# A change to a kernel

A Trainium2 kernel in raw Bass. Each change is traced through the code before it is run; then its result is given, and at the end why.

## The inputs

From the reference program:

~~~python
D_MODEL = 1024
BATCH = 1
SEQ = 512
DEPTH = 2
DEC_BATCH = 8
DEC_SEQ = 8
PAST_LEN = 1024
PAGE_SIZE = 128
N_A = DEPTH // 2
N_B = DEPTH - N_A
DN_HEADS = 6
DN_DK = 128
DN_DV = 128
DN_CONV = 4
DN_CHUNK = 64
DN_QKV = DN_HEADS * (2 * DN_DK + DN_DV)
DN_WIDTH = DN_HEADS * DN_DV
SB_HEADS = 12
SB_DH = 64
SB_WIDTH = SB_HEADS * SB_DH
SB_BIAS_INIT = -9.0
Q_BLOCK = 128
N_MEM = 256
MEM_HEADS = 4
MEM_DH = 64
MEM_WIDTH = MEM_HEADS * MEM_DH
D_FF = 2816
FFN_CONV = 3
EPS = 1e-6
A_DN_COLS = DN_QKV + DN_WIDTH + 2 * DN_HEADS
A_IN_COLS = A_DN_COLS + MEM_WIDTH
A_MIX = DN_WIDTH + MEM_WIDTH
B_IN_COLS = SB_WIDTH + MEM_WIDTH
B_MIX = SB_WIDTH + MEM_WIDTH
kernel_name = "yoco_deltanet_stickbreaking_decoder_step"
~~~

The reference program's inputs, by name, type and shape:

~~~text
x_prompt: float32 [1, 512, 1024]
x_sample: float32 [8, 8, 1024]
mem_prompt: float32 [1, 256, 1024]
cache_k: float32 [80, 128, 12, 64]
cache_v: float32 [80, 128, 12, 64]
page_table: int32 [8, 8]
cache_mem_k: float32 [2, 8, 256, 4, 64]
cache_mem_v: float32 [2, 8, 256, 4, 64]
state_dn: float32 [1, 8, 6, 128, 128]
state_dn_conv: float32 [1, 8, 3, 2304]
state_ffn_conv: float32 [2, 8, 2, 5632]
norm_mix_pre: float32 [2, 1024]
norm_mix_post: float32 [2, 1024]
norm_ffn_pre: float32 [2, 1024]
norm_ffn_post: float32 [2, 1024]
w_in_a: float32 [1, 1024, 3340]
w_out_a: float32 [1, 1024, 1024]
dn_conv_w: float32 [1, 4, 2304]
dn_a_log: float32 [1, 6]
dn_dt_bias: float32 [1, 6]
dn_o_gain: float32 [1, 128]
kv_norm: float32 [1024]
w_kv: float32 [1024, 1536]
w_in_b: float32 [1, 1024, 1024]
w_out_b: float32 [1, 1024, 1024]
sb_bias: float32 [1, 12]
mem_norm: float32 [2, 1024]
w_mem_kv: float32 [2, 1024, 512]
ffn_w_up: float32 [2, 1024, 5632]
ffn_conv_w: float32 [2, 3, 5632]
ffn_conv_b: float32 [2, 5632]
ffn_w_down: float32 [2, 2816, 1024]
~~~

## The kernel

This version passes the check below. Parts that the changes do not touch are left out, as marked.

~~~python
from contextlib import ExitStack
import numpy as np
import concourse.bass as bass
from concourse import mybir
from concourse.alu_op_type import AluOpType as ALU
ACT = mybir.ActivationFunctionType
F32 = mybir.dt.float32
F32R = mybir.dt.float32r
I32 = mybir.dt.int32
AX_X = mybir.AxisListType.X
P = 128
D_MODEL = 1024
KD = D_MODEL // P
SEQ = 512
DEC_B, DEC_T = 8, 8
NS = DEC_B * DEC_T
NT = SEQ + NS
HALF = NT // 2
DN_H = 6
QKV = 3 * DN_H
DN_TAPS, FF_TAPS = 4, 3
FF = 2816 // P
SB_H, DH = 12, 64
SBC = SB_H * DH // P
MEMC = 2
N_MEM = 256
PAGES = 8
NC = PAGES + 1
QC = 2 * DEC_T
ZW = PAGES * P + NS
SLOT = KD * P
# ... lines 32 to 35 left out
NCH = SEQ // P
KVR = SBC * NT + NCH * SBC * P + SBC * P
ARENA = (QKV + DN_H + 2 * KD) * NT + KVR
CH = ARENA // NT
LEVELS = 7
LEVELS_S = 3
class Steps:
    def __init__(self, sem, names):
        self.sem, self.names, self.n, self.next = sem, names, len(names), 0
    def mark(self, name):
        assert self.names[self.next % self.n] == name, (name, self.names[self.next % self.n])
        self.next += 1
# ... lines 48 to 53 stand in the diff
    f = lambda m: m.astype(np.float32)
    neg = lambda m: np.where(m, 0.0, NEG).astype(np.float32)
    levels = [f((s >> (l + 1) == t >> (l + 1)) & (((t >> l) & 1) == 1) & (((s >> l) & 1) == 0))
              for l in range(LEVELS)]
    common = np.concatenate([np.ones((P, P), np.float32), f(s == t)], 1)
    dn = np.concatenate(levels + [f(s <= t), neg(s <= t), f(same8 & (s <= t)), neg(same8 & (s <= t)), f(same8)], 1)
    b, col = np.arange(DEC_B)[None, :, None], np.arange(NS)[None, None, :]
    new = neg((col // DEC_T == b) & (col % DEC_T < s[:, :, None] % DEC_T)).reshape(P, -1)
    sb = np.concatenate([f(s >= t), neg(s < t), np.zeros((P, SEQ - P), np.float32), new], 1)
    return common, dn, sb
UNIT_PLAN = [("mem0", 4), ("mem1", 4), ("in_a", QKV + DN_H + MEMC), ("out_a", KD), ("up0", 2 * FF), ("down0", 3 * KD),
             ("v", SBC), ("k", SBC), ("in_b", SBC + MEMC), ("out_b", KD), ("up1", 2 * FF), ("down1", 3 * KD)]
UNITS = dict(UNIT_PLAN)
# ... lines 67 to 82 left out
def build(nc, d):
    with ExitStack() as ctx:
# ... lines 85 to 88 left out
        PB = ctx.enter_context(nc.psum_tensor("PB", [P, 8, 512], F32))
        hT = sb("hT", P, KD, NT)
        at = nc.sbuf_base
        arena = sb("arena", P, ARENA)
        BIG, MIX, XN = (QKV + DN_H), (QKV + DN_H) + KD, (QKV + DN_H) + 2 * KD
        big = arena[:, 0:BIG * NT]
        allv = arena[:, 0:CH * NT].rearrange("p (c n) -> p c n", n=NT)
        mixT, xnT = allv[:, BIG:MIX, :], allv[:, MIX:XN, :]
# ... lines 97 to 99 left out
        membuf = sb("membuf", P, 4 * SLOT)
# ... lines 101 to 116 left out
        sbias = sb("sbias", P, 2)
        biash = sb("biash", P, SB_H)
        pages = sb("pages", 1, DEC_B * PAGES, dt=I32)
        ones, ident = common[:, 0:P], common[:, P:2 * P]
# ... lines 121 to 124 left out
        strict8 = pconst[:, P + SEQ:P + SEQ + DEC_B * NS]
# ... lines 126 to 140 left out
        onec = small[:, 32:33]
# ... lines 142 to 148 left out
        kvT = kvr[:, 0:SBC * NT].rearrange("p (c n) -> p c n", c=SBC)
        o = SBC * NT
        vtok = kvr[:, o:o + NCH * SBC * P].rearrange("p (t n) -> p t n", t=NCH)
# ... lines 152 to 165 left out
        kv_stored, mkv_stored, queries = sem("kv_stored"), sem("mkv_stored"), sem("queries")
# ... lines 167 to 169 left out
        def store(eng, out, src):
            eng.dma_start(out, src).then_inc(stored, 16)
# ... lines 172 to 185 left out
        xflat = xnT[:, :, :].rearrange("p c n -> p (c n)")
# ... lines 187 to 208 left out
        def steps(prefix, table):
            return {e: Steps(sem(f"{prefix}_{e}"), names.split()) for e, names in table.items()}
# ... lines 211 to 263 left out
        def act_stats(act, name, src, n=NT, after=None):
            j = stat[name] - 1
            for k in range(KD):
                if j * KD + k >= 2:
                    act.wait_ge(sq_summed, j * KD + k - 1)
                if after:
                    act.wait_ge(hid, HID[after] - KD + k + 1)
                nc.scalar.activation(sq[:, k % 2, 0:n], src[:, k, 0:n], ACT.Square).then_inc(sq_ready, 1)
            act.wait_ge(sq_summed, (j + 1) * KD)
            before = {"mem": 0, "mix_pre0": applied["mem1"], "mix_post1": applied["mix_pre1"]}
# ... lines 274 to 281 left out
        def dve_apply(dve, stat_name, name, src, dst, n=NT):
# ... lines 283 to 290 left out
        def dve_residual(dve, name):
            src = downv if name.startswith("ffn") else outv
# ... lines 293 to 334 left out
        def pe_split(pe, name):
            u0, s0 = UNIT0[name], SPLIT0[name]
# ... lines 337 to 343 left out
        def pe_down(pe, name):
            u0, s0 = UNIT0[name], SPLIT0[name]
# ... lines 346 to 357 left out
        def pe_plain(pe, name, x, n=NT, swap=False, count=2, first=0):
            u0 = UNIT0[name] + first
            def unit(i, k):
# ... lines 361 to 367 left out
                else:
                    for t in range(-(-n // P)):
                        m = min(P, n - t * P)
                        dst = PB[0:m, k, t * P:(t + 1) * P] if t < 4 else PB[0:m, 2 + k, 0:P]
# ... lines 372 to 382 left out
        def act_evac(act, name, place, count, first=0, scale=1.0, func=ACT.Copy, split=True, split_end=True):
            u0 = UNIT0[name] + first
            def turn(i, ahead):
                for k in range(2):
                    act.wait_ge(unit_done, 2 * i + (u0 + k + 1))
                    for dst, src in place(i, k):
                        last = nc.scalar.activation(dst, src, func, scale=scale)
                    last.then_inc(evacuated, 1)
                    if ahead:
                        act_hi(act, name, i, k, first + 2)
# ... lines 393 to 400 left out
        def row(a, c, lo=0, hi=NT):
            if isinstance(c, int):
                return a[:, c, lo:hi]
            return a[:, bass.ds(c, 1), lo:hi].rearrange("p a n -> p (a n)")
# ... lines 405 to 407 left out
        def act_down(act, name):
            u0 = UNIT0[name]
            def turn(i, end):
                for m in range(2):
                    for third in range(3):
                        w = 3 * m + third
                        act.wait_ge(unit_done, 6 * i + (u0 + w + 1))
                        if third == 2:
                            for b in range(2):
                                last = nc.scalar.activation(row(downv, 2 * i + m, b * HALF, (b + 1) * HALF),
                                                            PB[:, 2 * b + m, 0:HALF], ACT.Copy)
                            last.then_inc(evacuated, 3)
                        if not (end and w >= 4):
                            act_hi(act, name, 3 * i, w % 2, w // 2 * 2 + 2)
# ... lines 422 to 427 left out
        def act_conv(act, name, taps, units):
            pad, u0, cb = taps - 1, UNIT0[name], conv_base[name]
            with act.Fori(0, units // 2) as i:
                for k in range(2):
# ... lines 432 to 443 left out
                    elif k == 0:
                        act.wait_ge(conv_done, 2 * i + (cb + k + 3))
                        act.wait_ge(y_ready, i + (cb // 2 + 1))
                        nc.scalar.activation(gate, acc[:, k, :], ACT.Gelu_apprx_tanh,
                                             bias=scalar_of(ffw[:, int(name[-1]), :, :], 2 * i, FF_TAPS)).then_inc(gated, 1)
                    else:
                        act.sem_inc(gated, 1)
        def dve_conv(dve, name, taps, units):
            cb, u0 = conv_base[name], UNIT0[name]
            wts = dnw if name == "in_a" else ffw[:, int(name[-1]), :, :]
            base = dv.value
# ... lines 455 to 486 left out
        def pool_conv(pool, name, taps, units):
            pad, cb, u0 = taps - 1, conv_base[name], UNIT0[name]
            st = cstate[:, 0:units * DEC_B * pad].rearrange("p (c b n) -> p c b n", c=units, b=DEC_B)
# ... lines 490 to 590 left out
        def dn_pe(pe, s, c, before, levels, T, sample):
# ... lines 592 to 668 left out
            if not sample:
                for g in G:
                    wait("act", f"wt{g}")
                    for h in range(3 * g, 3 * g + 3):
                        dst = bank(2 + g)[:, h - 3 * g, :]
# ... lines 674 to 677 left out
                for g in G:
                    wait("act", f"vn{g}")
                    for h in range(3 * g, 3 * g + 3):
                        dst = bank(4 + g)[:, h - 3 * g, :]
# ... lines 682 to 690 left out
            else:
                wait("pool", "qd")
                wait("dve", "vb1")
                for h in range(DN_H):
# ... lines 695 to 699 left out
                    dst = PB[0:T, 2 + h % 2, 0:P]
# ... lines 701 to 705 left out
                    dst = bank(4 + h // 3, P, T)[:, h % 3, :]
# ... lines 707 to 775 left out
        def dn_dve(dve, s, c, before, levels, T, sample, cols, out):
# ... lines 777 to 814 left out
            for l in range(1, levels):
                for g in G:
                    if l < levels - 1:
# ... lines 818 to 820 left out
                        nc.vector.tensor_tensor(heads(Tm, g, T, T), heads(Tm, g, T, T), bank(2 + g, T, T),
                                                ALU.subtract).then_inc(S_, mark(f"x{l}_{g}"))
                    wait("pe", f"xt{l}_{g}")
                    wait("dve", f"tt0{g}" if l == 1 else f"xt{l - 1}_{g}")
                    nc.vector.tensor_tensor(heads(TT, g, T, T), heads(TT, g, T, T), bank(4 + g, T, T),
                                            ALU.subtract).then_inc(S_, mark(f"xt{l}_{g}"))
            if not sample:
                for h in range(DN_H):
                    g = h // 3
                    wait("pe", f"s{g}")
                    nc.vector.scalar_tensor_tensor(out=Sst[:, h, :], in0=Sst[:, h, :], scalar=eg[:, h, T - 1:T],
                                                   in1=bank(6 + g)[:, h % 3, :], op0=ALU.mult, op1=ALU.add).then_inc(S_, mark(f"s{h}"))
            else:
                for h in range(DN_H):
# ... lines 835 to 846 left out
                    nc.vector.tensor_tensor(S8[h % 2].rearrange("p b n -> p (b n)"), S8[h % 2].rearrange("p b n -> p (b n)"),
                                            PB[:, 6:8, :].rearrange("p a n -> p (a n)"), ALU.add).then_inc(S_, mark(f"sn{h}"))
# ... lines 849 to 887 left out
        def dn_run(eng, e, fn, extra):
            eng.sem_inc(dn_p[e].sem, dn_p[e].n)
            eng.sem_inc(dn_s[e].sem, dn_s[e].n)
# ... lines 891 to 904 left out
        def pe_mem(pe, layer):
# ... lines 906 to 908 left out
            pe.sem_inc(s["pe"].sem, s["pe"].n)
            with pe.Fori(0, NCH) as t:
                pe.wait_ge(s["pool"].sem, s["pool"].at("st", t))
# ... lines 912 to 935 left out
            pe.sem_inc(s["pe"].sem, s["pe"].n)
            pe.wait_ge(s["pool"].sem, s["pool"].at("qz"))
            for g in G:
                pe.wait_ge(sp_["act"].sem, sp_["act"].at("o", NCH - 1))
# ... lines 940 to 960 left out
        def act_mem(act, layer):
            s, ss_ = ma[layer]
            act.sem_inc(s["act"].sem, s["act"].n)
            with act.Fori(0, NCH) as t:
                act.wait_ge(s["dve"].sem, s["dve"].at("mx", t))
                act.wait_ge(s["pe"].sem, s["pe"].at("tr", t - 1))
                for h in range(4):
                    nc.scalar.activation(prob[:, h, :], PB[:, h // 2, (h % 2) * N_MEM:(h % 2 + 1) * N_MEM], ACT.Exp,
                                         bias=vmax[:, h:h + 1], accum_out=vsum[:, h:h + 1]).then_inc(
# ... lines 970 to 972 left out
                nc.scalar.activation(probT[:, :, :], PB[:, 2:4, :].rearrange("p a (x t) -> p (a x) t", t=P),
                                     ACT.Copy).then_inc(s["act"].sem, s["act"].mark("tc"))
                act.wait_ge(s["pe"].sem, s["pe"].at("av", t))
                nc.scalar.activation(mixT[:, 6:8, bass.ds(t * P, P)], PB[:, 6, 0:2 * P].rearrange("p (f t) -> p f t", f=2),
                                     ACT.Copy).then_inc(s["act"].sem, s["act"].mark("o"))
            s = ss_
            act.sem_inc(s["act"].sem, s["act"].n)
            for g in G:
# ... lines 981 to 983 left out
                nc.scalar.activation(prob[:, 0, :], PB[:, 0, 0:N_MEM], ACT.Exp, bias=vmax[:, 0:1],
                                     accum_out=vsum[:, 0:1]).then_inc(s["act"].sem, s["act"].mark("e0"))
                act.wait_ge(s["pe"].sem, s["pe"].at("tr", g))
                nc.scalar.activation(probT[:, 0:2, :], PB[:, 2, 0:2 * P].rearrange("p (x t) -> p x t", x=2),
                                     ACT.Copy).then_inc(s["act"].sem, s["act"].mark("tc"))
                act.wait_ge(s["pe"].sem, s["pe"].at("av", g))
                for e in range(2):
                    for f in range(MEMC):
                        last = nc.scalar.activation(
                            mixT[64 * e:64 * e + 64, 6 + f, SEQ + 32 * g:SEQ + 32 * g + 32].rearrange("p (b t) -> p b t", b=4),
                            PB[64 * e:64 * e + 64, 6, f * 64:(f + 1) * 64].rearrange("p (b x) -> p b x", b=4)[:, :, 8 * e:8 * e + 8],
                            ACT.Copy)
                    last.then_inc(s["act"].sem, s["act"].mark(f"o{e}"))
        def dve_mem(dve, layer):
            s, ss_ = ma[layer]
            dve.sem_inc(s["dve"].sem, s["dve"].n)
            with dve.Fori(0, NCH) as t:
# ... lines 1001 to 1010 left out
            dve.sem_inc(s["dve"].sem, s["dve"].n)
            for g in G:
# ... lines 1013 to 1015 left out
                dve.wait_ge(s["act"].sem, s["act"].at("e0", g))
# ... lines 1017 to 1020 left out
        def pool_mem(pool, layer):
            s, ss_ = ma[layer]
            pool.sem_inc(ss_["pool"].sem, ss_["pool"].n)
            for h in range(4):
                e = h % 2
                last = nc.gpsimd.tensor_copy(qmblk[64 * e:64 * e + 64, h // 2, :, 8 * h:8 * h + 8],
                                             mq[64 * e:64 * e + 64, h // 2, SEQ:NT].rearrange("p (b t) -> p b t", b=DEC_B))
            last.then_inc(ss_["pool"].sem, ss_["pool"].mark("qz"))
            pool.wait_ge(ss_["pool"].sem, ss_["pool"].at("qz"))
            pool.sem_inc(s["pool"].sem, s["pool"].n)
            with pool.Fori(0, NCH) as t:
# ... lines 1032 to 1039 stand in the diff
        sP = [sbs[:, 2560:3840], membuf[:, 0:1280]]
# ... lines 1041 to 1080 stand in the diff
            with act.Fori(0, SBC) as i:
                for e in range(2):
                    act.wait_ge(s["dve"].sem, s["dve"].at(f"m{e}", i))
                    nc.scalar.activation(sP[e], sP[e], ACT.Exp).then_inc(s["act"].sem, s["act"].mark(f"e{e}"))
                    act.wait_ge(s["act"].sem, s["act"].at(f"e{e}", i))
                    nc.scalar.activation(sP[e], sP[e], ACT.Ln, bias=onec).then_inc(s["act"].sem, s["act"].mark(f"l{e}"))
                for e in range(2):
                    act.wait_ge(s["dve"].sem, s["dve"].at(f"d{e}", i))
                    nc.scalar.activation(zP[e], zP[e], ACT.Exp).then_inc(s["act"].sem, s["act"].mark(f"w{e}"))
                act.wait_ge(s["pe"].sem, s["pe"].at("v1", i))
                nc.scalar.activation(mixT[:, bass.ds(i, 1), 0:SEQ].rearrange("p a n -> p (a n)"), PB[:, 6, :],
                                     ACT.Copy).then_inc(s["act"].sem, s["act"].mark("o"))
        def dve_sbp(dve):
            s = spr
# ... lines 1095 to 1172 stand in the diff
                for w, (f0, f1) in enumerate(SETS):
                    for c in range(NC):
                        for f in range(f0, f1):
                            g, n = f - f0, P if c < PAGES else NS
                            v = vpage[:, c, f * P:(f + 1) * P] if c < PAGES else vnew64[0:NS, f * P:(f + 1) * P]
# ... lines 1178 to 1266 stand in the diff
            return lambda i, k: [(mkv[:, layer, 1, :, k * P:(k + 1) * P], PB[:, k, 0:N_MEM].rearrange("p (t n) -> p t n", t=2))]
        def v_place(i, k):
            col = bass.ds((2 * i + k) * P, P)
            return [(vtok[:, :, col], PB[:, k, :].rearrange("p (t n) -> p t n", t=NCH)),
                    (vnew64[0:NS, col], PB[0:NS, 2 + k, 0:P])]
        @block.tensor
        def _(pe):
            mn = [bigv[:, 0:KD, :], bigv[:, KD:2 * KD, :]]
            pe.wait_ge(mem_loaded, MEM_LOADS)
            pe_stats(pe, "mem", N_MEM)
# ... lines 1277 to 1288 left out
            for layer in range(2):
                if layer:
                    pe_stats(pe, "kv")
                    pe.wait_ge(normed, applied["kv"])
                    pe_plain(pe, "v", PLACE["k"][0], swap=True, count=SBC)
# ... lines 1294 to 1306 left out
        def _(act):
            act.sem_inc(gated, 2)
# ... lines 1309 to 1337 left out
            for layer in range(2):
                if layer:
# ... lines 1340 to 1351 left out
                    act.wait_ge(ssm["act"].sem, ssm["act"].at("m", DEC_B - 1))
# ... lines 1353 to 1372 left out
        def _(dve):
            dve.sem_inc(conv_done, 2)
            dve.sem_inc(y_ready, 1)
# ... lines 1376 to 1404 left out
        def _(pool):
# ... lines 1406 to 1408 left out
            nc.gpsimd.memset(onec, 1.0).then_inc(zeroed, 1)
            nc.gpsimd.memset(rawp[:, :, 0:DN_TAPS - 1], 0.0).then_inc(pads_zeroed, 1)
            pool.sem_inc(tail_kept, 2)
# ... lines 1412 to 1437 left out
            for layer in range(2):
                if layer:
                    pool.dma_start(pconst[:, 0:P + SEQ + DEC_B * NS], d["c_sb"]).then_inc(consts_b, 16)
# ... lines 1441 to 1475 left out
        def _(sp):
            def load(s, dst, src):
                sp.dma_start(dst, src).then_inc(s, 16)
# ... lines 1479 to 1484 left out
            def feed(name, first=0, count=None):
                n = UNITS[name] if count is None else count
                def pair(i, first):
                    u0, s0 = UNIT0[name] + first, SPLIT0[name] + first
                    own = first > 0 or not isinstance(i, int)
                    for k in range(2):
                        if (name if own else AFTER.get(name)) in PLAIN:
                            sp.wait_ge(unit_done, 2 * i + (u0 + k - 1))
                        elif u0:
                            sp.wait_ge(lo_ready, 2 * i + (s0 + k - 1))
                        r = 2 * i + (u0 + k)
                        src = d["w8"][r] if isinstance(r, int) else d["w8"][bass.ds(r, 1), :, :].rearrange("a p n -> p (a n)")
                        sp.dma_start(ring[:, k, :], src).then_inc(w_full[k], 16)
# ... lines 1498 to 1514 left out
            load(loaded, sbias[:, :], d["sb_bias_rows"])
# ... lines 1516 to 1518 left out
            sp.wait_ge(evacuated, UNIT0["in_a"])
            store(sp, d["o_mkv"], mkv[:, :, :, :, :].rearrange("p l w c n -> p (l w c n)"))
            feed("out_a", count=2)
            sp.wait_ge(unit_done, UNIT0["out_a"])
            for h in range(2):
                sp.dma_start(S8[h], d["state_dn"][h]).then_inc(s8_in[h], 16)
            sp.wait_ge(dn_p["dve"].sem, dn_p["dve"].at("s5", NCH - 1))
            store(sp, d["o_dns_p"], Sst[:, :, :])
            for h in range(DN_H):
                sp.wait_ge(dn_s["dve"].sem, dn_s["dve"].at(f"sn{h}"))
                sp.dma_start(d["o_dns_s"][h], S8[h % 2]).then_inc(s8_out, 16)
                if h + 2 < DN_H:
                    sp.wait_ge(s8_out, 16 * (h + 1))
                    sp.dma_start(S8[h % 2], d["state_dn"][h + 2]).then_inc(s8_in[h % 2], 16)
            sp.wait_ge(s8_out, 16 * DN_H)
            def mem_load(layer, g):
                sp.dma_start(km[:, :, :, :].rearrange("p b c m -> p b (c m)"),
                             d["cache_mk"][layer, 4 * g:4 * g + 4].rearrange("b p n -> p b n")).then_inc(mem_in, 16)
                sp.dma_start(vm[:, :, :, :].rearrange("p b c m -> p b (c m)"),
                             d["cache_mv"][layer, 4 * g:4 * g + 4].rearrange("b p n -> p b n")).then_inc(mem_in, 16)
            mem_load(0, 0)
            sp.wait_ge(ma[0][1]["pe"].sem, ma[0][1]["pe"].at("av", 0))
            mem_load(0, 1)
            feed("out_a", first=2, count=KD - 2)
            feed("up0")
            feed("down0")
            feed("v")
            feed("k")
            def page_loads(b):
# ... lines 1548 to 1556 stand in the diff
            sp.wait_ge(evacuated, UNIT0["in_b"])
            sp.dma_start(d["o_k"], kvT[:, :, :]).then_inc(kv_stored, 16)
            sp.dma_start(d["o_v"], vtok[:, :, :]).then_inc(kv_stored, 16)
            sp.dma_start(d["o_vs"], vnew64[0:NS, :]).then_inc(kv_stored, 16)
            sp.wait_ge(unit_done, UNIT0["out_b"])
            mem_load(1, 0)
            feed("out_b", count=2)
            page_loads(0)
            sp.wait_ge(ma[1][1]["pe"].sem, ma[1][1]["pe"].at("av", 0))
            mem_load(1, 1)
            with sp.Fori(1, DEC_B) as b:
# ... lines 1568 to 1571 left out
            sp.wait_ge(hid, HID["ffn_post1"])
            store(sp, d["o_y"].rearrange("c p n -> p c n"), hT[:, :, :])
            sp.wait_ge(kv_stored, 16 * 3)
            sp.wait_ge(stored, n_stored[0])
def kernel(**inputs):
# ... lines 1577 to 1592 left out
    def bias_rows(b):
        r = np.zeros((2, 4, 4, DEC_T), b.dtype)
# ... lines 1595 to 1655 left out
~~~

## The check

Each version is built for the chip and then run in the instruction-level simulator with its race detector on. The run must end, and the outputs must be finite and agree with the reference within bounds. A version can fail by a data race, a semaphore race, a deadlock, NaN or inf, wrong values, a read of memory that it has not written, or a refusal by the build. The simulator fills memory that was never written with NaN and refuses most reads of bytes that still belong to an earlier tile.

## Change 1, to the kernel above

~~~diff
--- before.py
+++ after.py
@@ -48,6 +48,10 @@
         return 1
     def at(self, name, turn=0):
         return (turn + 1) * self.n + self.names.index(name) + 1
+    def skip(self, eng, *names):
+        for name in names:
+            self.mark(name)
+        eng.sem_inc(self.sem, len(names))
 def constants():
     s, t = np.arange(P)[:, None], np.arange(P)[None, :]
     same8 = s // 8 == t // 8
@@ -1032,8 +1036,8 @@
                 pool.wait_ge(s["pe"].sem, s["pe"].at("sc", t - 1))
                 nc.gpsimd.tensor_copy(mqst, mq[:, :, bass.ds(t * P, P)]).then_inc(s["pool"].sem, s["pool"].mark("st"))
         spr = steps("sbp", dict(
-            pe="z0 z1 c0 c1 v0 v1", act="e0 l0 e1 l1 w0 w1 o",
-            dve="z0 m0 z1 m1 s0 s1 d0 d1", pool="st"))
+            pe="c0 c1 v0 z v1", act="e0 l0 e1 l1 w0 w1 o",
+            dve="z0 m0 s0 z1 m1 s1 d0 d1", pool="v qk"))
         zoff = [0, 512, 896, 1152]
         sbs = xs_[:, 0:4608]
         zP = [sbs[:, 0:1280], sbs[:, 1280:2560]]
@@ -1041,40 +1045,50 @@
         qst, kst = membuf[:, 1280:1792], membuf[:, 1792:2304]
         vstP = membuf[:, 2304:2816].rearrange("p (j n) -> p j n", j=NCH)
         zb = [(0, 0), (1, 0), (2, 0), (2, 256)]
-        def region(base, j):
+        def region(e, j):
             b, c = zb[j]
-            return PB[:, base + b, c:c + SEQ - j * P]
+            return PB[:, 3 * (1 - e) + b, c:c + SEQ - j * P]
         def zreg(a, j, lo=0):
             return a[:, zoff[j] + lo:zoff[j] + SEQ - j * P]
         def pe_sbp(pe):
-            s = spr
-            pe.sem_inc(s["pe"].sem, s["pe"].n)
-            with pe.Fori(0, SBC) as i:
-                pe.wait_ge(s["pool"].sem, s["pool"].at("st", i))
+            s = spr["pe"]
+            def scores(i):
+                pe.wait_ge(spr["pool"].sem, spr["pool"].at("qk", i - 1))
+                for j in range(NCH):
+                    for e in range(2):
+                        last = nc.tensor.matmul(region(e, j), kst[64 * e:64 * e + 64, j * P:(j + 1) * P],
+                                                qst[64 * e:64 * e + 64, j * P:SEQ], start=True, stop=True)
+                last.then_inc(s.sem, s.mark("z"))
+            def turn(i, end):
                 for e in range(2):
-                    pe.wait_ge(s["dve"].sem, s["dve"].at("z1", i - 1) if e == 0 else s["dve"].at("z0", i))
+                    pe.wait_ge(spr["dve"].sem, spr["dve"].at(f"s{e}", i))
                     for j in range(NCH):
-                        last = nc.tensor.matmul(region(0, j), kst[64 * e:64 * e + 64, j * P:(j + 1) * P],
-                                                qst[64 * e:64 * e + 64, j * P:SEQ], start=True, stop=True)
-                    last.then_inc(s["pe"].sem, s["pe"].mark(f"z{e}"))
-                for e in range(2):
-                    pe.wait_ge(s["dve"].sem, s["dve"].at(f"s{e}", i))
-                    pe.wait_ge(s["dve"].sem, s["dve"].at("d1", i - 1) if e == 0 else s["dve"].at("d0", i))
-                    for j in range(NCH):
-                        r = region(3, j)
+                        r = region(e, j)
                         nc_after = list(range(j + 1, NCH))
                         last = nc.tensor.matmul(r, suffix, zreg(sP[e], j), start=True, stop=not nc_after)
                         for jj in nc_after:
                             last = nc.tensor.matmul(r[:, (jj - j) * P:], ones, zreg(sP[e], jj), start=False,
                                                     stop=jj == NCH - 1)
-                    last.then_inc(s["pe"].sem, s["pe"].mark(f"c{e}"))
+                    last.then_inc(s.sem, s.mark(f"c{e}"))
                 for e in range(2):
-                    pe.wait_ge(s["act"].sem, s["act"].at(f"w{e}", i))
-                    pe.wait_ge(s["act"].sem, s["act"].at("o", i - 1))
+                    pe.wait_ge(spr["act"].sem, spr["act"].at(f"w{e}", i))
+                    if e == 0:
+                        pe.wait_ge(spr["pool"].sem, spr["pool"].at("v", i))
                     for j in range(NCH):
                         last = nc.tensor.matmul(PB[64 * e:64 * e + 64, 6, j * P:SEQ], vstP[:, j, 64 * e:64 * e + 64],
                                                 zreg(zP[e], j), start=j == 0, stop=j == NCH - 1)
-                    last.then_inc(s["pe"].sem, s["pe"].mark(f"v{e}"))
+                    last.then_inc(s.sem, s.mark(f"v{e}"))
+                    if e == 0 and end:
+                        s.skip(pe, "z")
+                    elif e == 0:
+                        pe.wait_ge(spr["dve"].sem, spr["dve"].at("d1", i))
+                        scores(i + 1)
+            s.skip(pe, "c0", "c1", "v0")
+            scores(0)
+            s.skip(pe, "v1")
+            with pe.Fori(0, SBC - 1) as i:
+                turn(i, False)
+            turn(SBC - 1, True)
         def act_sbp(act):
             s = spr
             act.sem_inc(s["act"].sem, s["act"].n)
@@ -1095,78 +1109,98 @@
             dve.sem_inc(s["dve"].sem, s["dve"].n)
             with dve.Fori(0, SBC) as i:
                 for e in range(2):
-                    dve.wait_ge(s["pe"].sem, s["pe"].at(f"z{e}", i))
-                    dve.wait_ge(s["pe"].sem, s["pe"].at(f"v{e}", i - 1))
+                    dve.wait_ge(s["pe"].sem, s["pe"].at("v1" if e else "z", i - 1))
                     bias = biash[:, bass.ds(2 * i + e, 1)]
                     for j in range(NCH):
-                        last = nc.vector.scalar_tensor_tensor(out=zreg(zP[e], j), in0=region(0, j), scalar=bias,
+                        last = nc.vector.scalar_tensor_tensor(out=zreg(zP[e], j), in0=region(e, j), scalar=bias,
                                                               in1=strict[:, 0:SEQ - j * P], op0=ALU.add, op1=ALU.add)
                     last.then_inc(s["dve"].sem, s["dve"].mark(f"z{e}"))
                     dve.wait_ge(s["dve"].sem, s["dve"].at(f"z{e}", i))
                     nc.vector.tensor_scalar(sP[e], zP[e], 40.0, None, ALU.min).then_inc(s["dve"].sem, s["dve"].mark(f"m{e}"))
-                for e in range(2):
                     dve.wait_ge(s["act"].sem, s["act"].at(f"l{e}", i))
                     nc.vector.tensor_tensor(sP[e], sP[e], zP[e], ALU.max).then_inc(s["dve"].sem, s["dve"].mark(f"s{e}"))
                 for e in range(2):
                     dve.wait_ge(s["pe"].sem, s["pe"].at(f"c{e}", i))
                     for j in range(NCH):
-                        last = nc.vector.tensor_tensor(zreg(zP[e], j), zreg(zP[e], j), region(3, j), ALU.subtract)
+                        last = nc.vector.tensor_tensor(zreg(zP[e], j), zreg(zP[e], j), region(e, j), ALU.subtract)
                     last.then_inc(s["dve"].sem, s["dve"].mark(f"d{e}"))
         def pool_sbp(pool):
-            s = spr
-            pool.sem_inc(s["pool"].sem, s["pool"].n)
-            with pool.Fori(0, SBC) as i:
-                pool.wait_ge(s["pe"].sem, s["pe"].at("v1", i - 1))
-                nc.gpsimd.tensor_copy(qst, mixT[:, bass.ds(i, 1), 0:SEQ].rearrange("p a n -> p (a n)"))
-                nc.gpsimd.tensor_copy(kst, kvT[:, bass.ds(i, 1), 0:SEQ].rearrange("p a n -> p (a n)"))
-                nc.gpsimd.tensor_copy(vstP, vtok[:, :, bass.ds(i * P, P)]).then_inc(s["pool"].sem, s["pool"].mark("st"))
-        ssm = steps("sbs", dict(pe="z " + " ".join(f"t{u}" for u in range(5)) + " v r",
-                                act="z0 z1 e0 l0 e1 l1 w0 w1 t0 t2 t4 o m",
-                                dve="k0 k1 m0 m1 s0 c0 s1 c1 d0 d1 t1 t3", pool="q"))
+            s = spr["pool"]
+            def queries_keys(i):
+                nc.gpsimd.tensor_copy(qst, row(mixT, i, 0, SEQ))
+                nc.gpsimd.tensor_copy(kst, row(kvT, i, 0, SEQ)).then_inc(s.sem, s.mark("qk"))
+            def values(i):
+                pool.wait_ge(spr["pe"].sem, spr["pe"].at("v1", i - 1))
+                nc.gpsimd.tensor_copy(vstP, vtok[:, :, bass.ds(i * P, P)]).then_inc(s.sem, s.mark("v"))
+            s.skip(pool, "v")
+            queries_keys(0)
+            with pool.Fori(0, SBC - 1) as i:
+                values(i)
+                queries_keys(i + 1)
+            values(SBC - 1)
+            s.skip(pool, "qk")
+        ssm = steps("sbs", dict(pe="t0 t1 z t2 t3 t4 v r", act="t0 z0 t2 z1 t4 e0 l0 e1 l1 o m w0 w1",
+                                dve="t1 k0 m0 t3 k1 m1 s0 c0 s1 c1 d0 d1", pool="q"))
         kpage = big[:, 0:PAGES * SBC * P].rearrange("p (c n) -> p c n", c=PAGES)
         vpage = big[:, PAGES * SBC * P:2 * PAGES * SBC * P].rearrange("p (c n) -> p c n", c=PAGES)
         k_in, v_in = sem("k_in"), sem("v_in")
         SROWS = [P, P // 2]
         PAST = PAGES * P
-        zS = [xflat[0:SROWS[w], w * ZW:(w + 1) * ZW] for w in range(2)]
+        zSb = [[xflat[0:SROWS[w], (2 * x + w) * ZW:(2 * x + w + 1) * ZW] for w in range(2)] for x in range(2)]
         sS = [membuf[0:SROWS[w], w * ZW:(w + 1) * ZW] for w in range(2)]
         TW = P + P // 2
-        wT = membuf[:, 0:NC * TW].rearrange("p (c r) -> p c r", c=NC)
+        wT = membuf[:, 2 * ZW:2 * ZW + NC * TW].rearrange("p (c r) -> p c r", c=NC)
         oS = big[:, 12288:12288 + 2 * P]
         qs = big[:, 12288 + 2 * P:12288 + 2 * P + SBC * 32].rearrange("p (f x) -> p f x", f=SBC)
         SETS = [(0, 4), (4, SBC)]
         units_of = [(0, 2), (2, 4), (4, 6), (6, PAGES - 1), (PAGES - 1, NC)]
+        def sbs_run(eng, turn):
+            turn(-1, 1, False, True)
+            with eng.Fori(0, DEC_B // 2 - 1) as i:
+                for x in range(2):
+                    turn(2 * i + x, x, True, True)
+            turn(DEC_B - 2, 0, True, True)
+            turn(DEC_B - 1, 1, True, False)
         def pe_sbs(pe):
-            s = ssm
-            pe.sem_inc(s["pe"].sem, s["pe"].n)
-            with pe.Fori(0, DEC_B) as b:
-                pe.wait_ge(k_in, b * (16 * PAGES) + 16 * PAGES)
-                pe.wait_ge(s["pool"].sem, s["pool"].at("q", b))
-                pe.wait_ge(s["act"].sem, s["act"].at("z1", b - 1))
-                for w, (f0, f1) in enumerate(SETS):
-                    for span in range(3):
-                        for f in range(f0, f1):
-                            g = f - f0
-                            if span < 2:
-                                rhs = kpage[:, 4 * span:4 * span + 4, f * P:(f + 1) * P]
-                                dst = PB[32 * g:32 * g + 32, 2 * w + span, :].rearrange("p (c n) -> p c n", c=4)
-                            else:
-                                rhs, dst = kvT[:, f, SEQ:NT], PB[32 * g:32 * g + 32, 4, w * NS:(w + 1) * NS]
-                            last = nc.tensor.matmul(dst, qs[:, f, :], rhs, start=True, stop=True)
-                last.then_inc(s["pe"].sem, s["pe"].mark("z"))
-                for u, (c0, c1) in enumerate(units_of):
-                    if u >= 2:
-                        e = "act" if u % 2 == 0 else "dve"
-                        pe.wait_ge(s[e].sem, s[e].at(f"t{u - 2}", b))
-                    elif u == 0:
-                        pe.wait_ge(s["act"].sem, s["act"].at("w1", b))
-                    for c in range(c0, c1):
-                        n = P if c < PAGES else NS
-                        for w in range(2):
-                            o = (c - c0) * TW + w * P
-                            last = nc.tensor.transpose(PB[0:n, 5 + u % 2, o:o + SROWS[w]], zS[w][:, c * P:c * P + n],
-                                                       ident[0:SROWS[w], 0:SROWS[w]])
-                    last.then_inc(s["pe"].sem, s["pe"].mark(f"t{u}"))
+            s, S = ssm, ssm["pe"]
+            def transpose(b, x, u):
+                c0, c1 = units_of[u]
+                for c in range(c0, c1):
+                    n = P if c < PAGES else NS
+                    for w in range(2):
+                        o = (c - c0) * TW + w * P
+                        last = nc.tensor.transpose(PB[0:n, 5 + u % 2, o:o + SROWS[w]], zSb[x][w][:, c * P:c * P + n],
+                                                   ident[0:SROWS[w], 0:SROWS[w]])
+                last.then_inc(S.sem, S.mark(f"t{u}"))
+            def turn(b, x, now, after):
+                if now:
+                    pe.wait_ge(s["act"].sem, s["act"].at("w1", b - 1))
+                    transpose(b, x, 0)
+                    transpose(b, x, 1)
+                else:
+                    S.skip(pe, "t0", "t1")
+                if after:
+                    pe.wait_ge(k_in, b * (16 * PAGES) + 32 * PAGES)
+                    pe.wait_ge(s["pool"].sem, s["pool"].at("q", b))
+                    for w, (f0, f1) in enumerate(SETS):
+                        for span in range(3):
+                            for f in range(f0, f1):
+                                g = f - f0
+                                if span < 2:
+                                    rhs = kpage[:, 4 * span:4 * span + 4, f * P:(f + 1) * P]
+                                    dst = PB[32 * g:32 * g + 32, 2 * w + span, :].rearrange("p (c n) -> p c n", c=4)
+                                else:
+                                    rhs, dst = kvT[:, f, SEQ:NT], PB[32 * g:32 * g + 32, 4, w * NS:(w + 1) * NS]
+                                last = nc.tensor.matmul(dst, qs[:, f, :], rhs, start=True, stop=True)
+                    last.then_inc(S.sem, S.mark("z"))
+                else:
+                    S.skip(pe, "z")
+                if not now:
+                    return S.skip(pe, "t2", "t3", "t4", "v", "r")
+                for u in (2, 3, 4):
+                    e = "act" if u % 2 == 0 else "dve"
+                    pe.wait_ge(s[e].sem, s[e].at(f"t{u - 2}", b))
+                    transpose(b, x, u)
                 pe.wait_ge(s["act"].sem, s["act"].at("t4", b))
                 pe.wait_ge(s["dve"].sem, s["dve"].at("t3", b))
                 pe.wait_ge(v_in, b * (16 * PAGES) + 16 * PAGES)
@@ -1178,89 +1212,115 @@
                             last = nc.tensor.matmul(PB[32 * g:32 * g + 32, 7, w * P:(w + 1) * P],
                                                     wT[0:n, c, w * P + 32 * g:w * P + 32 * g + 32], v,
                                                     start=c == 0, stop=c == NC - 1)
-                last.then_inc(s["pe"].sem, s["pe"].mark("v"))
+                last.then_inc(S.sem, S.mark("v"))
                 pe.wait_ge(s["act"].sem, s["act"].at("o", b))
                 for w in range(2):
                     last = nc.tensor.transpose(PB[:, 5, w * P:w * P + SROWS[w]], oS[0:SROWS[w], w * P:(w + 1) * P],
                                                ident[0:SROWS[w], 0:SROWS[w]])
-                last.then_inc(s["pe"].sem, s["pe"].mark("r"))
+                last.then_inc(S.sem, S.mark("r"))
+            sbs_run(pe, turn)
         def sbs_t_evac(u):
             c0, c1 = units_of[u]
             parts = [(c0, c1, P)] if c1 < NC else [(c0, PAGES, P), (PAGES, NC, NS)]
             return [(wT[0:n, a:b, :], PB[0:n, 5 + u % 2, (a - c0) * TW:(b - c0) * TW].rearrange("p (c r) -> p c r", c=b - a))
                     for a, b, n in parts]
         def act_sbs(act):
-            s = ssm
-            S_, mark = s["act"].sem, s["act"].mark
-            act.sem_inc(S_, s["act"].n)
-            with act.Fori(0, DEC_B) as b:
-                wait = lambda e, name, it=b: act.wait_ge(s[e].sem, s[e].at(name, it))
-                wait("pe", "z")
-                for w in range(2):
-                    r = SROWS[w]
-                    nc.scalar.activation(zS[w][:, 0:PAST], PB[0:r, 2 * w:2 * w + 2, :].rearrange("p a n -> p (a n)"),
-                                         ACT.Identity, bias=sbias[0:r, w:w + 1])
-                    nc.scalar.activation(zS[w][:, PAST:ZW], PB[0:r, 4, w * NS:(w + 1) * NS], ACT.Identity,
-                                         bias=sbias[0:r, w:w + 1]).then_inc(S_, mark(f"z{w}"))
-                for w in range(2):
-                    wait("dve", f"m{w}")
-                    nc.scalar.activation(sS[w], sS[w], ACT.Exp).then_inc(S_, mark(f"e{w}"))
-                    wait("act", f"e{w}")
-                    nc.scalar.activation(sS[w], sS[w], ACT.Ln, bias=onec[0:SROWS[w], :]).then_inc(S_, mark(f"l{w}"))
-                for w in range(2):
-                    wait("dve", f"d{w}")
-                    nc.scalar.activation(zS[w], zS[w], ACT.Exp).then_inc(S_, mark(f"w{w}"))
-                for u in range(0, len(units_of), 2):
+            s, S = ssm, ssm["act"]
+            def turn(b, x, now, after):
+                zn = zSb[1 - x]
+                wait = lambda e, name: act.wait_ge(s[e].sem, s[e].at(name, b))
+                def transposed(u):
+                    if not now:
+                        return S.skip(act, f"t{u}")
                     wait("pe", f"t{u}")
-                    wait("dve", "d1")
                     for dst, src in sbs_t_evac(u):
                         last = nc.scalar.activation(dst, src, ACT.Copy)
-                    last.then_inc(S_, mark(f"t{u}"))
-                wait("pe", "v")
-                nc.scalar.activation(oS[:, 0:P], PB[:, 7, 0:P], ACT.Copy)
-                nc.scalar.activation(oS[0:P // 2, P:2 * P], PB[0:P // 2, 7, P:2 * P], ACT.Copy).then_inc(S_, mark("o"))
-                wait("pe", "r")
-                for e in range(2):
-                    for w, (f0, f1) in enumerate(SETS):
-                        src = PB[64 * e:64 * e + 64, 5, w * P:w * P + SROWS[w]].rearrange("p (g x) -> p g x", x=32)
-                        last = nc.scalar.activation(mixT[64 * e:64 * e + 64, f0:f1, bass.ds(b * DEC_T + SEQ, DEC_T)],
-                                                    src[:, :, 8 * e:8 * e + 8], ACT.Copy)
-                last.then_inc(S_, mark("m"))
+                    last.then_inc(S.sem, S.mark(f"t{u}"))
+                def scores(w):
+                    if not after:
+                        return S.skip(act, f"z{w}")
+                    r = SROWS[w]
+                    wait("pe", "z")
+                    nc.scalar.activation(zn[w][:, 0:PAST], PB[0:r, 2 * w:2 * w + 2, :].rearrange("p a n -> p (a n)"),
+                                         ACT.Identity, bias=sbias[0:r, w:w + 1])
+                    nc.scalar.activation(zn[w][:, PAST:ZW], PB[0:r, 4, w * NS:(w + 1) * NS], ACT.Identity,
+                                         bias=sbias[0:r, w:w + 1]).then_inc(S.sem, S.mark(f"z{w}"))
+                transposed(0)
+                scores(0)
+                transposed(2)
+                scores(1)
+                transposed(4)
+                for w in range(2):
+                    if not after:
+                        S.skip(act, f"e{w}", f"l{w}")
+                        continue
+                    wait("dve", f"m{w}")
+                    nc.scalar.activation(sS[w], sS[w], ACT.Exp).then_inc(S.sem, S.mark(f"e{w}"))
+                    wait("act", f"e{w}")
+                    nc.scalar.activation(sS[w], sS[w], ACT.Ln, bias=onec[0:SROWS[w], :]).then_inc(S.sem, S.mark(f"l{w}"))
+                if now:
+                    wait("pe", "v")
+                    nc.scalar.activation(oS[:, 0:P], PB[:, 7, 0:P], ACT.Copy)
+                    nc.scalar.activation(oS[0:P // 2, P:2 * P], PB[0:P // 2, 7, P:2 * P], ACT.Copy).then_inc(S.sem, S.mark("o"))
+                    wait("pe", "r")
+                    for e in range(2):
+                        for w, (f0, f1) in enumerate(SETS):
+                            src = PB[64 * e:64 * e + 64, 5, w * P:w * P + SROWS[w]].rearrange("p (g x) -> p g x", x=32)
+                            last = nc.scalar.activation(mixT[64 * e:64 * e + 64, f0:f1, bass.ds(b * DEC_T + SEQ, DEC_T)],
+                                                        src[:, :, 8 * e:8 * e + 8], ACT.Copy)
+                    last.then_inc(S.sem, S.mark("m"))
+                else:
+                    S.skip(act, "o", "m")
+                for w in range(2):
+                    if not after:
+                        S.skip(act, f"w{w}")
+                        continue
+                    wait("dve", f"d{w}")
+                    nc.scalar.activation(zn[w], zn[w], ACT.Exp).then_inc(S.sem, S.mark(f"w{w}"))
+            sbs_run(act, turn)
         def dve_sbs(dve):
-            s = ssm
-            S_, mark = s["dve"].sem, s["dve"].mark
-            dve.sem_inc(S_, s["dve"].n)
-            with dve.Fori(0, DEC_B) as b:
-                wait = lambda e, name, it=b: dve.wait_ge(s[e].sem, s[e].at(name, it))
-                for w in range(2):
+            s, S = ssm, ssm["dve"]
+            def turn(b, x, now, after):
+                zn = zSb[1 - x]
+                wait = lambda e, name: dve.wait_ge(s[e].sem, s[e].at(name, b))
+                for w, u in enumerate((1, 3)):
+                    if now:
+                        wait("pe", f"t{u}")
+                        for dst, src in sbs_t_evac(u):
+                            last = nc.vector.tensor_copy(dst, src)
+                        last.then_inc(S.sem, S.mark(f"t{u}"))
+                    else:
+                        S.skip(dve, f"t{u}")
+                    if not after:
+                        S.skip(dve, f"k{w}", f"m{w}")
+                        continue
                     wait("act", f"z{w}")
-                    nc.vector.tensor_tensor(zS[w][:, PAST:ZW], zS[w][:, PAST:ZW],
-                                            strict8[0:SROWS[w], bass.ds(b * NS, NS)], ALU.add).then_inc(S_, mark(f"k{w}"))
-                wait("pe", "v", b - 1)
-                for w in range(2):
+                    nc.vector.tensor_tensor(zn[w][:, PAST:ZW], zn[w][:, PAST:ZW],
+                                            strict8[0:SROWS[w], bass.ds((b + 1) * NS, NS)], ALU.add).then_inc(
+                                                S.sem, S.mark(f"k{w}"))
                     wait("dve", f"k{w}")
-                    nc.vector.tensor_scalar(sS[w], zS[w], 40.0, None, ALU.min).then_inc(S_, mark(f"m{w}"))
+                    nc.vector.tensor_scalar(sS[w], zn[w], 40.0, None, ALU.min).then_inc(S.sem, S.mark(f"m{w}"))
+                if not after:
+                    return S.skip(dve, "s0", "c0", "s1", "c1", "d0", "d1")
                 for w in range(2):
                     wait("act", f"l{w}")
-                    nc.vector.tensor_tensor(sS[w], sS[w], zS[w], ALU.max).then_inc(S_, mark(f"s{w}"))
+                    nc.vector.tensor_tensor(sS[w], sS[w], zn[w], ALU.max).then_inc(S.sem, S.mark(f"s{w}"))
                     wait("dve", f"s{w}")
                     back = sS[w][:, ::-1]
-                    nc.vector.tensor_tensor_scan(back, back, back, 0.0, ALU.add, ALU.max).then_inc(S_, mark(f"c{w}"))
+                    nc.vector.tensor_tensor_scan(back, back, back, 0.0, ALU.add, ALU.max).then_inc(S.sem, S.mark(f"c{w}"))
                 for w in range(2):
                     wait("dve", f"c{w}")
-                    nc.vector.tensor_tensor(zS[w], zS[w], sS[w], ALU.subtract).then_inc(S_, mark(f"d{w}"))
-                for u in (1, 3):
-                    wait("pe", f"t{u}")
-                    for dst, src in sbs_t_evac(u):
-                        last = nc.vector.tensor_copy(dst, src)
-                    last.then_inc(S_, mark(f"t{u}"))
+                    nc.vector.tensor_tensor(zn[w], zn[w], sS[w], ALU.subtract).then_inc(S.sem, S.mark(f"d{w}"))
+            sbs_run(dve, turn)
         def pool_sbs(pool):
-            s = ssm
-            pool.sem_inc(s["pool"].sem, s["pool"].n)
-            with pool.Fori(0, DEC_B) as b:
-                pool.wait_ge(s["pe"].sem, s["pe"].at("z", b - 1))
+            S = ssm["pool"]
+            def queries(b):
                 nc.gpsimd.tensor_copy(qs[:, :, 0:QC], qblk[:, :, bass.ds(b, 1), :].rearrange("p f a x -> p f (a x)")).then_inc(
-                    s["pool"].sem, s["pool"].mark("q"))
+                    S.sem, S.mark("q"))
+            queries(0)
+            with pool.Fori(0, DEC_B - 1) as b:
+                pool.wait_ge(ssm["pe"].sem, ssm["pe"].at("z", b - 1))
+                queries(b + 1)
         def mem_place(layer, which):
             if which == 0:
                 return lambda i, k: [(mkv[:, layer, 0, k, :], PB[:, k, 0:N_MEM])]
@@ -1548,9 +1608,9 @@
                 at = [sp.value_load(pages[0:1, b * PAGES + j:b * PAGES + j + 1] if isinstance(b, int)
                                     else pages[0:1, bass.ds(b * PAGES + j, 1)],
                                     min_val=0, max_val=d["kpages"].shape[0] - 1) for j in range(PAGES)]
-                for cache, dst, s, used in (("kpages", kpage, k_in, "z"), ("vpages", vpage, v_in, "v")):
+                for cache, dst, s, used, turn in (("kpages", kpage, k_in, "z", b - 2), ("vpages", vpage, v_in, "v", b - 1)):
                     if not isinstance(b, int):
-                        sp.wait_ge(ssm["pe"].sem, ssm["pe"].at(used, b - 1))
+                        sp.wait_ge(ssm["pe"].sem, ssm["pe"].at(used, turn))
                     for j in range(PAGES):
                         sp.dma_start(dst[:, j, :], d[cache][bass.ds(at[j], 1), :, :].rearrange("a p n -> p (a n)")).then_inc(s, 16)
             feed("in_b")
~~~

### Trace

1. Hunks in order.
 - `Steps.skip`: marks names, then one `eng.sem_inc`.
 - `spr`: new name lists for PE, DVE and Pool.
 - `region(e, j)`: e=0 in banks 3-5, e=1 in banks 0-2.
 - `pe_sbp`: scores of head pair i+1 are issued inside turn i.
 - `dve_sbp`: `s{e}` joins the first loop.
 - `pool_sbp`: split into `v` and `qk`.
 - `ssm`: new lists; `zSb` doubled in `xflat`; `wT` moved to `membuf[:, 2*ZW:]`.
 - PE/ACT/DVE `*_sbs`: turns -1 to 7 with skips.
 - `pool_sbs`: one query block ahead.
 - `page_loads`: K waits on `z` at b-2, V on `v` at b-1.

2. Does `mark` keep its order? PE sbp has 5 names. The prologue marks c0 c1 v0, z, v1; the loop body marks 5; the last turn marks 5 with z skipped. Pool marks v, qk in the prologue, 2 in the body, 2 at the end. `sbs_run` traces turn -1, two body turns, then turns 6 and 7, and every branch marks the full list: 8 PE, 13 ACT, 12 DVE. `mark` asserts nothing.

3. Do the counts agree? `at("z", -1)` = 0*5+4 = 4: three skips and the score matmul. `at("v1", -1)` = 5, the whole prologue. `at("qk", -1)` = 2. For sbs, `at("q", b)` = b+2, met by `queries(b+1)`. `k_in` at b=-1 waits -128+256 = 128, the eight loads of page set 0; at b=0, 256. These match.

4. Sbp PSUM. Region sizes are 512, 384, 256 and 128 columns; bank 2 of each triple holds 0-255 and 256-383, so each output fits. c0(i) overwrites the e=0 scores after `s0`, which follows the DVE's own wait on z0. c1 is alike. In the last bank the j=2 accumulation is issued completely before j=3's `start=True`, so the cleared bits hurt no open group. `scores(i+1)` waits for `d1` at i; d0 is earlier on that FIFO. While c0 writes banks 3-5, DVE reads z1 from 0-2. Distinct banks.

5. The PE wait on `o` at i-1 is gone. Can v0(i) overwrite bank 6 under ACT? v0 waits for w0(i) = 7(i+1)+5, later in ACT's list than o(i-1) = 7i+7, and `o` is attached to its copy. Covered.

6. Sbp SBUF. DVE z0(i) overwrites `zP[0]`, last read by v0(i-1); its wait is z at i-1, listed after v0, and matmuls complete in program order. z1 waits for v1(i-1). `values(i)` waits for v1(i-1) before rewriting `vstP`. Since v1(i-1) follows z(i) in PE order, `queries_keys(i+1)` also replaces `qst`/`kst` only after scores(i). At i=0 the target 5 needs every prologue increment. Row i+1 of `mixT` is read as a query while `o` writes row i: different rows.

7. Sbp progress: z0, m0, e0, l0, s0, z1, m1, l1, s1, then c0, d0, w0, v0; d1 needs c1, already issued before v0; then z(i+1). No cycle. The last turn skips z and indexes nothing beyond SBC-1.

8. `queries_keys(0)` no longer follows a PE wait. Is `membuf[:, 1280:2304]` free then? Its earlier users and Pool's preceding waits, beyond `pool_mem`, are in omitted lines, as is the order of `pool_mem` against `pool_sbp`. The printed lines show no conflicting access; this remains a risk.

9. Sbs space: four blocks of 1088 make 4352 columns of `xflat`'s 8*576 = 4608. `sS` takes 0-2175 of `membuf`; `wT` takes 2176 to 2176+9*192 = 3904, under 4096. `sS` and `wT` no longer overlap, which answers the removed waits on `v` at b-1 and on `d1`.

10. Sbs buffers. Turn b transposes `zSb[x]` and writes `zSb[1-x]`. Turn -1 has x=1 and fills block 0; turn 0 reads block 0; turn 6 x=0, turn 7 x=1. ACT z0(b) rewrites the block read by transposes of b-1; it waits for `z` of turn b, issued after those. `wT` at turn b is rewritten after t0(b)/t1(b), which follow v(b-1) on PE. `sS` is rewritten after z(b), which followed w1(b-1), hence d1(b-1).

11. Sbs PSUM. The old PE wait on `z1` is gone; turn b waits for `w1` at b-1, listed after z1(b-1). Bank 5 for t0(b) follows m(b-1), also before w1. Bank 6's last DVE read t3(b-1) was awaited before v(b-1). Turn -1 writes banks 0-4 only: the printed readers of sbp and sample memory attention end their reads of these before PE's last matmuls there.

12. Sbs progress, turn 0: PE t0, t1, z(1); ACT t0, z0, t2, z1, t4; DVE t1, k0, m0, t3, k1, m1; PE t2, t3, t4, v. ACT e0 to l1, then o on v, r, m, then w on d. DVE needs l only. K pages b wait for `z` at b-2 (b=1: target 3, two skips plus z), and turn b-1 needs those pages; V pages b wait for v(b-1). `qs` is rewritten after z of b-1. No cycle.

13. Does `skip` break attribution? After `scores(0)`, `s.skip(pe, "v1")` follows an attached increment. If that sequencer increment fired before the matmuls ended, the count would be 3+1 = 4 and meet `at("z", -1)`. The same shape occurs after `values(SBC - 1)`, in ACT's `skip z0` behind t0(7), and in the final w skips behind m. The Trainium skill's PSUM page says a sequencer increment is no completion signal for preceding engine work. This is a genuine exposure on the chip.

14. How far does it decide the check? The unchanged `act_conv` also increments `gated` from the Gelu at k=0 and from `act.sem_inc(gated, 1)` at k=1. Its intermediate waits and its waiters are omitted, so it does not prove safety; it does make it likelier that same-engine increments count in program order here. Whether `sem_inc` compiles to a draining instruction is not shown. The suspicion remains open.

15. Operands: the engines are unchanged, and Pool still touches SBUF only. `row` accepts int or register; `strict8` at b=-1 starts at 0.

16. Weighing: buffers, banks, counts and progress close. The leading danger is the filler increments of step 13, which would first show as a semaphore race; next is step 8. The riskiest new access is the early `scores(i + 1)` into both triples, closed by the wait on `d1` at i. The forecast is a pass, with clear doubt about the fillers.

Verdict before the run: it passes the check (chance of passing: 63 in 100).

### Result

The version failed with a semaphore race.

~~~text
SemaphoreRace: DVE (I-8730) waits for semaphore $164 sbp_pe >= 4, which can be met by PE (I-2387) (incremented it to 3), PE (I-2396) (incremented it to 4) and also by PE (I-2387) (incremented it to 3), PE (I-2397) (incremented it to 5): on hardware the wait may pass after either.
~~~

## Trying a fix

Step 13 of the trace found this fault: I-2387 is the filler for `c0 c1 v0`, I-2396 the attached `z` of `scores(0)`, and I-2397 the filler `v1`. The DVE's wait for `sbp_pe` >= 4 can count I-2397 in place of I-2396. Each later filler needs a wait for its predecessors' count.

~~~diff
--- before.py
+++ after.py
@@ -49,5 +49,8 @@
     def at(self, name, turn=0):
         return (turn + 1) * self.n + self.names.index(name) + 1
-    def skip(self, eng, *names):
+    def skip(self, eng, turn, *names):
+        before = self.at(names[0], turn) - 1
+        if before:
+            eng.wait_ge(self.sem, before)
         for name in names:
             self.mark(name)
@@ -1080,11 +1083,11 @@
                     last.then_inc(s.sem, s.mark(f"v{e}"))
                     if e == 0 and end:
-                        s.skip(pe, "z")
+                        s.skip(pe, i, "z")
                     elif e == 0:
                         pe.wait_ge(spr["dve"].sem, spr["dve"].at("d1", i))
                         scores(i + 1)
-            s.skip(pe, "c0", "c1", "v0")
+            s.skip(pe, -1, "c0", "c1", "v0")
             scores(0)
-            s.skip(pe, "v1")
+            s.skip(pe, -1, "v1")
             with pe.Fori(0, SBC - 1) as i:
                 turn(i, False)
@@ -1133,5 +1136,5 @@
                 pool.wait_ge(spr["pe"].sem, spr["pe"].at("v1", i - 1))
                 nc.gpsimd.tensor_copy(vstP, vtok[:, :, bass.ds(i * P, P)]).then_inc(s.sem, s.mark("v"))
-            s.skip(pool, "v")
+            s.skip(pool, -1, "v")
             queries_keys(0)
             with pool.Fori(0, SBC - 1) as i:
@@ -1139,5 +1142,5 @@
                 queries_keys(i + 1)
             values(SBC - 1)
-            s.skip(pool, "qk")
+            s.skip(pool, SBC - 1, "qk")
         ssm = steps("sbs", dict(pe="t0 t1 z t2 t3 t4 v r", act="t0 z0 t2 z1 t4 e0 l0 e1 l1 o m w0 w1",
                                 dve="t1 k0 m0 t3 k1 m1 s0 c0 s1 c1 d0 d1", pool="q"))
@@ -1179,5 +1182,5 @@
                     transpose(b, x, 1)
                 else:
-                    S.skip(pe, "t0", "t1")
+                    S.skip(pe, b, "t0", "t1")
                 if after:
                     pe.wait_ge(k_in, b * (16 * PAGES) + 32 * PAGES)
@@ -1195,7 +1198,7 @@
                     last.then_inc(S.sem, S.mark("z"))
                 else:
-                    S.skip(pe, "z")
+                    S.skip(pe, b, "z")
                 if not now:
-                    return S.skip(pe, "t2", "t3", "t4", "v", "r")
+                    return S.skip(pe, b, "t2", "t3", "t4", "v", "r")
                 for u in (2, 3, 4):
                     e = "act" if u % 2 == 0 else "dve"
@@ -1232,5 +1235,5 @@
                 def transposed(u):
                     if not now:
-                        return S.skip(act, f"t{u}")
+                        return S.skip(act, b, f"t{u}")
                     wait("pe", f"t{u}")
                     for dst, src in sbs_t_evac(u):
@@ -1239,5 +1242,5 @@
                 def scores(w):
                     if not after:
-                        return S.skip(act, f"z{w}")
+                        return S.skip(act, b, f"z{w}")
                     r = SROWS[w]
                     wait("pe", "z")
@@ -1253,5 +1256,5 @@
                 for w in range(2):
                     if not after:
-                        S.skip(act, f"e{w}", f"l{w}")
+                        S.skip(act, b, f"e{w}", f"l{w}")
                         continue
                     wait("dve", f"m{w}")
@@ -1271,8 +1274,8 @@
                     last.then_inc(S.sem, S.mark("m"))
                 else:
-                    S.skip(act, "o", "m")
+                    S.skip(act, b, "o", "m")
                 for w in range(2):
                     if not after:
-                        S.skip(act, f"w{w}")
+                        S.skip(act, b, f"w{w}")
                         continue
                     wait("dve", f"d{w}")
@@ -1291,7 +1294,7 @@
                         last.then_inc(S.sem, S.mark(f"t{u}"))
                     else:
-                        S.skip(dve, f"t{u}")
+                        S.skip(dve, b, f"t{u}")
                     if not after:
-                        S.skip(dve, f"k{w}", f"m{w}")
+                        S.skip(dve, b, f"k{w}", f"m{w}")
                         continue
                     wait("act", f"z{w}")
@@ -1302,5 +1305,5 @@
                     nc.vector.tensor_scalar(sS[w], zn[w], 40.0, None, ALU.min).then_inc(S.sem, S.mark(f"m{w}"))
                 if not after:
-                    return S.skip(dve, "s0", "c0", "s1", "c1", "d0", "d1")
+                    return S.skip(dve, b, "s0", "c0", "s1", "c1", "d0", "d1")
                 for w in range(2):
                     wait("act", f"l{w}")
~~~

Before `v1` the PE now waits for -1 * 5 + 5 + 5 - 1 = 4, so the filler follows `z`. Every other `skip` gets the same order; all its turns are plain integers, since the loop bodies take no filler. Each wait counts only the engine's own earlier increments, so no cycle arises, and totals stay. What remains is a fault hidden behind this one, chiefly the early `queries_keys(0)` writing `membuf`, whose earlier users are left out. Chance of passing: 77 in 100.

The patched version passed the check.

The pass confirms that ordering the fillers clears the race and that no second fault shows in the check; it was not run on a chip. The patch cures the fault and keeps the pipelining. "Each later filler needs a wait" is too wide: a filler directly behind another needs none. "Every other `skip`" is false too: where `before` is 0 no wait is emitted. The engine now pauses at fillers in first and last turns. `act_conv`'s `gated` looks alike in the printed lines; its waiters, and waits that may order its increments, are left out.

## Why change 1 failed

The deciding rule is in the Trainium skill's PSUM page: sequencer instructions, semaphore ops among them, wait only for earlier engine work to be dispatched, whereas an increment attached to the matmul fires on completion. Before the change the only bare increment of `sbp_pe`, `pe.sem_inc(s["pe"].sem, s["pe"].n)`, stood ahead of every attached one of its run.

A chip could be harmed: `dve_sbp` could read score banks too early, or while PE writes them, which that page reports as `PSUM_COLLISION`.

The trace in hindsight. Step 13 found the fault. Step 14 went wrong in setting it aside: "it does make it likelier that same-engine increments count in program order here". That inferred a rule from `act_conv`, whose waits and waiters were not all in view, against the rule step 13 had just cited. Step 16 then forecast a pass.

The printed code sufficed: `skip` is a bare `eng.sem_inc`, `scores(0)` carries an attached increment, and no wait separates them. Step 3 named the increments meant to make up each total ("three skips and the score matmul"), but did not ask whether another increment could meet the target first.

Step 2's "`mark` asserts nothing" is false as worded: it does assert the order, and no assertion fires. Step 13's other sites, such as `skip` of qk after `values(SBC - 1)`, are guarded in the patched version too. The early `queries_keys(0)` of step 8 remains unchanged there, and the check passes with it.

To carry over. When a change adds a bare `sem_inc` to a counting semaphore after an engine instruction that increments the same one, test whether the bare increment can stand in for the unfinished one at any waiter's target. A wait on the earlier count orders the two; by the PSUM page, so does putting the increment on a drain instruction. A bare increment that is ordered after the waiter's own wait is safe as well.
